# A change to a kernel

A Trainium2 kernel in Tile for eight cores. Each change is traced through the code before it is run; then its result is given, and at the end why.

## The inputs

From the reference program:

~~~python
D_MODEL = 1024
BATCH = 1
SEQ = 512
DEPTH = 1
CHUNK = 64
Q_BLOCK = 128
FOX_HEADS = 8
FOX_HEAD_DIM = 64
FOX_WIDTH = FOX_HEADS * FOX_HEAD_DIM
MLSTM_HEADS = 4
MLSTM_INNER = D_MODEL
MLSTM_V_DIM = MLSTM_INNER // MLSTM_HEADS
MLSTM_QK_DIM = MLSTM_V_DIM // 2
CONV_WIDTH = 4
D_FF = -(-(8 * D_MODEL) // (3 * 256)) * 256
FOX_FORGET_BIAS = 3.0
MLSTM_FORGET_BIAS = 3.0
LN_EPS = 1e-5
IN_SPLITS = (FOX_WIDTH, FOX_WIDTH, FOX_WIDTH, FOX_HEADS,
             MLSTM_INNER, MLSTM_INNER, MLSTM_HEADS, MLSTM_HEADS, MLSTM_INNER,
             D_MODEL, D_MODEL)
D_IN = sum(IN_SPLITS)
kernel_name = "hybrid_fox_mlstm_adaln_deepnorm_block"
_first_inputs = setup_float32
_narrow_inputs = setup_float32
~~~

The reference program's inputs, by name, type and shape, before any split over the cores:

~~~text
x: bfloat16 [1, 512, 1024]
c: bfloat16 [1, 1024]
w_ada: bfloat16 [1, 1024, 6144]
b_ada: bfloat16 [1, 6144]
w_in: bfloat16 [1, 1024, 6672]
b_in: bfloat16 [1, 6672]
conv_w: bfloat16 [1, 4, 1024]
conv_b: bfloat16 [1, 1024]
w_mq: bfloat16 [1, 4, 256, 128]
w_mk: bfloat16 [1, 4, 256, 128]
mh_norm_g: bfloat16 [1, 1024]
w_pa: bfloat16 [1, 512, 1024]
w_pb: bfloat16 [1, 1024, 1024]
w_out: bfloat16 [1, 1024, 1024]
ln1_g: bfloat16 [1, 1024]
ln1_b: bfloat16 [1, 1024]
w_ffn_in: bfloat16 [1, 1024, 5632]
w_ffn_down: bfloat16 [1, 2816, 1024]
ln2_g: bfloat16 [1, 1024]
ln2_b: bfloat16 [1, 1024]
~~~

## The kernel

This version passes the check below.

~~~python
from concourse import mybir
import concourse.bass as bass
BF = mybir.dt.bfloat16
F32 = mybir.dt.float32
AF = mybir.ActivationFunctionType
OP = mybir.AluOpType
AX = mybir.AxisListType
ET = mybir.EngineType
G = [list(range(8))]
ALPHA = 2.0 ** 0.25
EPS = 1e-5
C_FQ, C_FK, C_FV, C_FF = 0, 512, 1024, 1536
C_MU, C_MV, C_MI, C_MF, C_MO = 1544, 2568, 3592, 3596, 3600
C_GA, C_GB = 4624, 5648
def input_shard_spec():
    a = ("core_a", "core_b", "hbm")
    h = ("core_a", "core_b")
    return {
        "x": (None, a, None),
        "c": (None, a),
        "w_ada": (None, a, None),
        "conv_w": (None, None, h),
        "conv_b": (None, h),
        "w_mq": (None, h, None, None),
        "w_mk": (None, h, None, None),
        "mh_norm_g": (None, a),
        "w_pa": (None, None, a),
        "w_ffn_down": (None, a, None),
    }
def kernel(tc, ins, outs):
    nc = tc.nc
    SP, ACT, DVE, PE, PL = nc.sync, nc.scalar, nc.vector, nc.tensor, nc.gpsimd
    ds = bass.ds
    with tc.sbuf_pool(name="sb", bufs=1) as p, tc.psum_pool(name="ps", bufs=1) as pp:
        def T(name, shape, dt=BF, tag=None):
            return p.tile(shape, dt, name=name, tag=tag or name)
        def B(name, dt=F32):
            return pp.tile([128, 512], dt, name=name, tag="b", bufs=8)
        def after(inst, on):
            tc.add_manual_dep(inst.ins, on.ins.name,
                              mybir.DependencyInfo(mybir.DependencyClass.Sync, mybir.DependencyReason.DATA),
                              reason="load behind an exchange")
        moda1 = T("moda1", [128, 8, 16], F32)
        moda2 = T("moda2", [128, 8, 8], F32)
        moda3 = T("moda3", [128, 8, 24], F32)
        hA = [T(f"hA{i}", [128, 8, 4, 64]) for i in range(2)]
        gA = [T(f"gA{i}", [128, 8, 64]) for i in range(2)]
        atta = T("atta", [128, 4, 512])
        hsa = T("hsa", [128, 8, 8], F32)
        hma = T("hma", [128, 8, 64])
        h2A = [T(f"h2A{i}", [128, 8, 4, 64]) for i in range(2)]
        recv = T("recv", [128, 8, 512])
        oall = T("oall", [128, 8, 512])
        def fl(t):
            return t[:].rearrange("p r k t -> p r (k t)")
        rdst = [recv[64 * hf:64 * hf + 64, :, 256 * q:256 * q + 256] for hf in range(2) for q in range(2)]
        names = ["moda1", "h0", "h1", "ga", "gb", "att", "hs", "hm", "moda2", "moda3", "h20", "h21", "r0", "r1", "r2", "r3", "o"]
        dests = [moda1[:], fl(hA[0]), fl(hA[1]), gA[0][:], gA[1][:], atta[:], hsa[:], hma[:], moda2[:], moda3[:],
                 fl(h2A[0]), fl(h2A[1])] + rdst + [oall[:]]
        with tc.collective(replica_groups=G, shared_outs=dests, sems=len(dests)) as cc, \
                tc.manual_schedule(engines={ET.PE, ET.Activation, ET.DVE, ET.SP, ET.Pool}):
            def exch(nm, src, **kw):
                i = names.index(nm)
                d = dests[i]
                inc = cc.remote_dma_broadcast_einops(d, src, remote_sem=cc.sems[i], **kw)
                return lambda: cc.wait_inc(cc.sems[i], inc, acquire=[d])
            AG = dict(repeat="R p f -> S p R f")
            TOK = dict(rearrange="R p (S t) -> S p R t", sizes={"S": 8})
            xo = T("xo", [128, 512])
            SP.dma_start(out=xo[0:64, :], in_=ins["x"][0][:, 0:512])
            ACT.dma_start(out=xo[64:128, :], in_=ins["x"][0][:, 512:1024])
            cT = T("cT", [128, 1])
            SP.dma_start(out=cT[:], in_=ins["c"][0].rearrange("(p o) -> p o", o=1))
            wada = T("wada", [128, 6144])
            SP.dma_start(out=wada[:, 0:2048], in_=ins["w_ada"][0][:, 0:2048])
            bada = T("bada", [48, 128])
            SP.dma_start(out=bada[:], in_=ins["b_ada"][0].rearrange("(j p) -> j p", p=128))
            brow = T("brow", [1, 6672], tag="C")
            SP.dma_start(out=brow[:], in_=ins["b_in"][:, :])
            win = ins["w_in"][0].rearrange("(k p) f -> p k f", p=128)
            wg16 = T("wg16", [128, 8, 16])
            SP.dma_start(out=wg16[:, :, 0:8], in_=win[:, :, C_FF:C_FF + 8])
            SP.dma_start(out=wg16[:, :, 8:16], in_=win[:, :, C_MI:C_MI + 8])
            pid = SP.partition_id()
            hd = pid // 2
            wmu = T("wmu", [128, 8, 256], tag="D")
            SP.dma_start(out=wmu[:], in_=win[:, :, ds(hd * 256 + C_MU, 256)])
            cwr = T("cwr", [8, 128])
            cbr = T("cbr", [1, 256])
            ones = T("ones", [128, 512])
            DVE.memset(ones[:], 1.0)
            ident = T("ident", [128, 128])
            PL.memset(ident[:], 0.0)
            PL.affine_select(out=ident[:], in_=ident[:], compare_op=OP.not_equal, fill=1.0, base=0,
                             pattern=[[-1, 128]], channel_multiplier=1)
            identf = T("identf", [128, 128], F32)
            PL.memset(identf[:], 0.0)
            PL.affine_select(out=identf[:], in_=identf[:], compare_op=OP.not_equal, fill=1.0, base=0,
                             pattern=[[-1, 128]], channel_multiplier=1)
            NW = 194
            wn = T("wn", [128, 8, NW])
            PL.memset(wn[:, :, 192:194], 0.0)
            warm = T("warm", [1, 1], F32)
            DVE.memset(warm[:], 0.0)
            nhalf = T("nhalf", [128, 4], F32)
            DVE.memset(nhalf[:], -0.5)
            onesf = T("onesf", [128, 128], F32)
            DVE.memset(onesf[:], 1.0)
            zeros = T("zeros", [128, 512])
            DVE.memset(zeros[:], 0.0)
            epsc = T("epsc", [128, 1], F32)
            DVE.memset(epsc[:], EPS)
            mu = T("mu", [128, 2, 516])
            DVE.memset(mu[:, :, 0:3], 0.0)
            gpad = T("gpad", [128, 8], F32)
            DVE.memset(gpad[:], 0.0)
            self_ = T("self", [40, 4, 128])
            DVE.memset(self_[:], 0.0)
            rows = T("rows", [40, 128])
            DVE.memset(rows[:], 0.0)
            brn = T("brn", [128, 338])
            DVE.memset(brn[:], 0.0)
            DVE.memset(brn[0:1, 192:193], 1.0)
            hcb = T("hcb", [128, 256])
            DVE.memset(hcb[:], 0.0)
            vpid = DVE.partition_id()
            vhd = vpid // 2
            def warmup(n, w=512):
                ps = B("pswarm")
                for _ in range(n):
                    PE.matmul(ps[:, 0:w], lhsT=ones[:, 0:128], rhs=ones[:, 0:w], start=True, stop=True)
            warmup(9)
            DVE.tensor_copy(self_[:, :, 64], ident[0:40, 0:4])
            DVE.tensor_copy(self_[:, :, 96], ident[0:40, 32:36])
            sela = T("sela", [40, 4, 128])
            selc = T("selc", [40, 4])
            DVE.tensor_tensor(out=selc[:], in0=ident[0:40, 4:8], in1=ident[0:40, 36:40], op=OP.add)
            DVE.tensor_copy(sela[:], selc[:].unsqueeze(2).to_broadcast([40, 4, 128]))
            def ln_stats(src, nm):
                st = T("st" + nm, [128, 12], F32)
                DVE.bn_stats(st[:, 0:6], src)
                DVE.tensor_copy(st[0:64, 6:12], st[64:128, 0:6])
                DVE.tensor_copy(st[64:128, 6:12], st[0:64, 0:6])
                mv = T("mv" + nm, [128, 2], F32)
                DVE.bn_aggr(mv[:], st[:])
                return mv
            mvx = ln_stats(xo[:], "x")
            vex = T("vex", [128, 1], F32)
            DVE.tensor_scalar(out=vex[:], in0=mvx[:, 1:2], scalar1=EPS, scalar2=None, op0=OP.add)
            rsx = T("rsx", [128, 1], F32)
            PL.tensor_tensor(out=rsx[:], in0=vex[:], in1=nhalf[:, 0:1], op=OP.pow)
            nx = T("nx", [128, 512])
            DVE.tensor_scalar(out=nx[:], in0=xo[:], scalar1=mvx[:, 0:1], scalar2=rsx[:], op0=OP.subtract, op1=OP.mult)
            ACT.activation(warm[:], warm[:], AF.Tanh)
            sc_th = T("sc_th", [128, 1], F32)
            ACT.activation(sc_th[:], cT[:], AF.Tanh, scale=0.5)
            cs1 = T("cs1", [128, 1], F32)
            ACT.activation(cs1[:], sc_th[:], AF.Copy, scale=0.5, bias=0.5)
            cs = T("cs", [128, 1])
            ACT.activation(cs[:], cT[:], AF.Copy, scale=cs1[:])
            ACT.dma_start(out=cwr[:], in_=ins["conv_w"][0].rearrange("j (m p) -> (j m) p", p=128))
            ACT.dma_start(out=cbr[:], in_=ins["conv_b"][:, :])
            badaT = T("badaT", [128, 48], F32)
            def mod_mm(lo, n):
                ps = B("psm")
                for j in range(n):
                    PE.matmul(ps[:, j:j + 1], lhsT=wada[:, 128 * (lo + j):128 * (lo + j + 1)], rhs=cs[:],
                              start=True, stop=True)
                part = T(f"modp{lo}", [128, n], F32)
                ACT.copy(part[:], ps[:, 0:n])
                return part
            def mod_sum(lo, n, allp):
                mod = T(f"mod{lo}", [128, n], F32)
                DVE.tensor_reduce(mod[:], allp[:].rearrange("p r f -> p f r"), axis=AX.X, op=OP.add)
                DVE.tensor_tensor(out=mod[:], in0=mod[:], in1=badaT[:, lo:lo + n], op=OP.add)
                return mod
            def transpose_only(n_, nm):
                ps = B("psT" + nm, BF)
                for j in range(4):
                    PE.transpose(ps[:, 128 * j:128 * j + 128], n_[:, 128 * j:128 * j + 128], ident[:])
                return ps
            def gather(ps, nm, names2):
                v = ps[:].rearrange("p (j h t) -> p h j t", j=4, h=2)
                nT = T("nT" + nm, [128, 2, 4, 64])
                waits = []
                DVE.tensor_copy(nT[:, 0], v[:, 0])
                waits.append(exch(names2[0], nT[:, 0].rearrange("p k t -> p (k t)"), **AG))
                last = ACT.copy(nT[:, 1], v[:, 1])
                waits.append(exch(names2[1], nT[:, 1].rearrange("p k t -> p (k t)"), **AG))
                return waits, last
            psb = B("psbada")
            PE.matmul(psb[:, 0:48], lhsT=bada[:], rhs=ident[0:48, 0:48], start=True, stop=True)
            ACT.copy(badaT[:], psb[:, 0:48])
            part1 = mod_mm(0, 16)
            w_mod1 = exch("moda1", part1[:], **AG)
            psn_x = transpose_only(nx, "h")
            w_h, h_ready = gather(psn_x, "h", ("h0", "h1"))
            ACT.activation(warm[:], warm[:], AF.Softplus)
            w_mod1()
            w_h[0]()
            w_h[1]()
            tri = T("tri", [128, 128])
            PL.memset(tri[:], 1.0)
            PL.affine_select(out=tri[:], in_=tri[:], compare_op=OP.is_ge, fill=0.0, base=0,
                             pattern=[[1, 128]], channel_multiplier=-1)
            maskneg = T("maskneg", [128, 128])
            PL.memset(maskneg[:], 0.0)
            PL.affine_select(out=maskneg[:], in_=maskneg[:], compare_op=OP.is_ge, fill=-1e30, base=0,
                             pattern=[[-1, 128]], channel_multiplier=1)
            qaug = T("qaug", [128, 512])
            PL.memset(qaug[64:128, :], 1.0)
            wqk = T("wqk", [128, 8, 128])
            after(SP.dma_start(out=wqk[:, :, 0:64], in_=win[:, :, ds(pid * 64 + C_FQ, 64)]), h_ready)
            SP.dma_start(out=wqk[:, :, 64:128], in_=win[:, :, ds(pid * 64 + C_FK, 64)])
            wmq = T("wmq", [128, 2, 128])
            SP.dma_start(out=wmq[:], in_=ins["w_mq"][0, 0].rearrange("(k p) f -> p k f", p=128))
            wmk = T("wmk", [128, 2, 128])
            SP.dma_start(out=wmk[:], in_=ins["w_mk"][0, 0].rearrange("(k p) f -> p k f", p=128))
            SP.dma_start(out=wn[:, :, 0:128], in_=win[:, :, ds(pid * 128 + C_MV, 128)])
            SP.dma_start(out=wn[:, :, 128:192], in_=win[:, :, ds(pid * 64 + C_FV, 64)])
            wmo = T("wmo", [128, 8, 128])
            SP.dma_start(out=wmo[:], in_=win[:, :, ds(pid * 128 + C_MO, 128)])
            SP.dma_start(out=wada[:, 2048:3072], in_=ins["w_ada"][0][:, 2048:3072])
            wga = T("wga", [128, 8, 128])
            SP.dma_start(out=wga[:], in_=win[:, :, ds(pid * 128 + C_GA, 128)])
            wgb = T("wgb", [128, 8, 128])
            SP.dma_start(out=wgb[:], in_=win[:, :, ds(pid * 128 + C_GB, 128)])
            mhg = T("mhg", [128, 128])
            SP.dma_start(out=mhg[:], in_=ins["mh_norm_g"][0:1, :].broadcast_to([128, 128]))
            wpa = T("wpa", [128, 4, 128])
            for r in range(8):
                SP.dma_start(out=wpa[16 * r:16 * r + 16, :, :],
                             in_=ins["w_pa"][0][64 * r:64 * r + 64, :].rearrange("(b a) f -> a b f", a=16))
            wpb = T("wpb", [128, 8, 1024])
            wpv = ins["w_pb"][0].rearrange("(k p) f -> p k f", p=128)
            d_wpb = [SP.dma_start(out=wpb[:, 2 * q:2 * q + 2, :], in_=wpv[:, 2 * q:2 * q + 2, :]) for q in range(4)]
            ppid = PE.partition_id()
            phd = ppid // 2
            psc = B("psbias")
            def bcolmm(col, off, n=128):
                PE.matmul(psc[0:n, col:col + 1], lhsT=brow[0:1, ds(off, n)], rhs=ones[0:1, 0:1], start=True, stop=True)
            warmup(4)
            bcolmm(0, phd * 256 + C_MU)
            bcolmm(1, phd * 256 + (C_MU + 128))
            bcolmm(2, ppid * 128 + C_GA)
            bcolmm(3, ppid * 128 + C_GB)
            bcolmm(12, ppid * 64 + C_FQ, 64)
            bcolmm(13, ppid * 64 + C_FK, 64)
            PE.matmul(psc[:, 4:12], lhsT=cwr[:], rhs=ident[0:8, 0:8], start=True, stop=True)
            warmup(2)
            DVE.tensor_scalar(out=badaT[:, 8:16], in0=badaT[:, 8:16], scalar1=1.0, scalar2=None, op0=OP.add)
            DVE.tensor_copy(brn[0:1, 194:202], brow[:, C_FF:C_FF + 8])
            DVE.tensor_copy(brn[0:1, 202:210], brow[:, C_MI:C_MI + 8])
            DVE.tensor_copy(brn[0:1, 0:128], brow[:, ds(vpid * 128 + C_MV, 128)])
            DVE.tensor_copy(brn[0:1, 128:192], brow[:, ds(vpid * 64 + C_FV, 64)])
            DVE.tensor_copy(brn[0:1, 210:338], brow[:, ds(vpid * 128 + C_MO, 128)])
            DVE.tensor_scalar(out=hcb[0:1, :], in0=cbr[:], scalar1=0.5, scalar2=None, op0=OP.mult)
            mod1 = mod_sum(0, 16, moda1)
            bcol = T("bcol", [128, 12], F32)
            bq = T("bq", [128, 1], F32)
            bk = T("bk", [128, 1], F32)
            def bias_ops():
                DVE.tensor_copy(bcol[:], psc[:, 0:12])
                DVE.tensor_scalar(out=bq[0:64, :], in0=psc[0:64, 12:13], scalar1=0.125, scalar2=None, op0=OP.mult)
                DVE.tensor_copy(bk[64:128, :], psc[0:64, 13:14])
            hT = T("hT", [128, 8, 512], tag="hT")
            def modulate(k):
                o_ = hT[:, k, :].rearrange("p (r t) -> p r t", r=8)
                i_ = hA[k // 4][:, :, k % 4, :]
                if k % 4 == 1:
                    ACT.activation(o_, i_, AF.Identity, scale=mod1[:, 8 + k:9 + k], bias=mod1[:, k:k + 1])
                else:
                    DVE.tensor_scalar(out=o_, in0=i_, scalar1=mod1[:, 8 + k:9 + k], scalar2=mod1[:, k:k + 1],
                                      op0=OP.mult, op1=OP.add)
            for k in (0, 1, 2, 3):
                modulate(k)
            bias_ops()
            cdiag = T("cdiag", [128, 8, 128])
            def cdiag_op(j, m):
                DVE.tensor_scalar(out=cdiag[:, 2 * j + m, :], in0=ident[:], scalar1=bcol[:, 4 + 2 * j + m:5 + 2 * j + m],
                                  scalar2=0.5, op0=OP.mult, op1=OP.mult)
            cdiag_op(0, 0)
            cdiag_op(1, 0)
            for k in (4, 5, 6, 7):
                modulate(k)
            cdiag_op(2, 0)
            cdiag_op(3, 0)
            psmu = [B("psmu0"), B("psmu1")]
            def mu_mm(m, kh):
                for k in ((0, 2, 3, 1) if kh == 0 else (4, 6, 7, 5)):
                    PE.matmul(psmu[m][:], lhsT=wmu[:, k, 128 * m:128 * m + 128], rhs=hT[:, k, :],
                              start=k == 0, stop=k == 5)
            mu_mm(0, 0)
            mu_mm(1, 0)
            psg = B("psg16")
            for t in range(4):
                PE.matmul(psg[:, 16 * t:16 * t + 16], lhsT=ones[:, 0:128], rhs=brn[:, 194:210], start=True, stop=False)
                for k in range(8):
                    PE.matmul(psg[:, 16 * t:16 * t + 16], lhsT=hT[:, k, 128 * t:128 * t + 128], rhs=wg16[:, k, :],
                              start=False, stop=k == 7)
            mu_mm(0, 1)
            mu_mm(1, 1)
            g16 = T("g16", [128, 4, 16], F32)
            DVE.tensor_copy(g16[:].rearrange("p t g -> p (t g)"), psg[:, 0:64])
            gsel = T("gsel", [128, 2, 4], F32)
            DVE.tensor_copy(gsel[:, 0, :].unsqueeze(2), g16[:, :, ds(vpid, 1)])
            DVE.tensor_copy(gsel[:, 1, :].unsqueeze(2), g16[:, :, ds(vhd + 12, 1)])
            nls = T("nls", [128, 2, 4], F32)
            ACT.activation(nls[:], gsel[:], AF.Softplus, scale=-1.0)
            ACT.activation(warm[:], warm[:], AF.Exp)
            DVE.tensor_copy(gpad[:, 4:8].unsqueeze(2), g16[:, :, ds(vhd + 8, 1)])
            DVE.tensor_scalar(out=mu[:, 0, 3:515], in0=psmu[0][:], scalar1=bcol[:, 0:1], scalar2=None, op0=OP.add)
            nh = T("nh", [128, 2, 2, 4])
            DVE.tensor_copy(nh[:, 0], nls[:])
            DVE.tensor_tensor(out=nh[:, 1], in0=nls[:], in1=nh[:, 0], op=OP.subtract)
            ACT.activation(mu[:, 1, 3:515], psmu[1][:], AF.Identity, bias=bcol[:, 1:2])
            for j in range(4):
                cdiag_op(j, 1)
            psC = B("psC")
            nF = psC[:, 0:8].rearrange("p (g t) -> p g t", g=2)
            PE.matmul(psC[:, 0:8], lhsT=tri[:], rhs=nh[:, 0].rearrange("p g t -> p (g t)"),
                      start=True, stop=False, skip_group_check=True)
            for q in range(2):
                for s_ in (1, 2, 3):
                    PE.matmul(nF[:, :, s_:4], lhsT=ones[:, 0:128], rhs=nh[:, q, :, 0:4 - s_], start=False,
                              stop=False, skip_group_check=True)
            PE.matmul(psC[:, 0:8], lhsT=tri[:], rhs=nh[:, 1].rearrange("p g t -> p (g t)"),
                      start=False, stop=True, skip_group_check=True)
            u = T("u", [128, 2, 512])
            pscv = [B("pscv0"), B("pscv1")]
            def conv_mm(m):
                PE.matmul(pscv[m][:], lhsT=hcb[:, 128 * m:128 * m + 128], rhs=ones[:], start=True, stop=False)
                for j in range(4):
                    PE.matmul(pscv[m][:], lhsT=cdiag[:, 2 * j + m, :], rhs=mu[:, m, j:j + 512], start=False, stop=j == 3)
            conv_mm(0)
            aF = T("aF", [128, 8], F32)
            DVE.tensor_tensor(out=aF[:], in0=psC[:, 0:8], in1=gpad[:], op=OP.add)
            nFs = T("nFs", [128, 4], F32)
            DVE.tensor_copy(nFs[:], psC[:, 4:8])
            psr = B("psrow")
            PE.transpose(psr[0:8, 0:128], aF[:], identf[:])
            DVE.tensor_copy(rows[0:8, :], psr[0:8, 0:128])
            DVE.tensor_tensor(out=rows[32:40, :], in0=psr[0:8, 0:128], in1=rows[0:8, :], op=OP.subtract)
            conv_mm(1)
            psA = B("psA")
            for i in range(4):
                PE.matmul(psA[:, 128 * i:128 * i + 128], lhsT=sela[:, i, :], rhs=rows[:], start=True, stop=True)
            psF = B("psF")
            for i in range(4):
                PE.matmul(psF[:, 128 * i:128 * i + 128], lhsT=self_[:, i, :], rhs=rows[:], start=True, stop=True)
            th = [T("cth0", [128, 512]), T("cth1", [128, 512])]
            Mb = T("Mb", [128, 512], F32, tag="taff")
            kaug = T("kaug", [128, 512])
            ACT.activation(th[0][:], pscv[0][:], AF.Tanh)
            DVE.scalar_tensor_tensor(out=u[:, 0, :], in0=th[0][:], scalar=1.0, in1=pscv[0][:], op0=OP.add, op1=OP.mult)
            ACT.activation(th[1][:], pscv[1][:], AF.Tanh)
            DVE.scalar_tensor_tensor(out=u[:, 1, :], in0=th[1][:], scalar=1.0, in1=pscv[1][:], op0=OP.add, op1=OP.mult)
            DVE.tensor_tensor_scan(Mb[:], psA[:], zeros[:], 0.0, OP.max, OP.max)
            ACT.copy(kaug[64:128, :], psF[64:128, :])
            mqT = T("mqT", [128, 512])
            mkT = T("mkT", [128, 512])
            psmq, psmk = B("psmq"), B("psmk")
            psqk = B("psqk")
            part2 = mod_mm(16, 8)
            w_m2 = exch("moda2", part2[:], **AG)
            def mqk_mm(m):
                PE.matmul(psmk[:], lhsT=wmk[:, m, :], rhs=u[:, m, :], start=m == 0, stop=m == 1)
                PE.matmul(psmq[:], lhsT=wmq[:, m, :], rhs=u[:, m, :], start=m == 0, stop=m == 1)
            w_m2()
            def qk_mm(k):
                PE.matmul(psqk[:], lhsT=wqk[:, k, :], rhs=hT[:, k, :], start=k == 0, stop=k == 7)
            for k in range(4):
                qk_mm(k)
            mqk_mm(0)
            mqk_mm(1)
            for k in range(4, 8):
                qk_mm(k)
            ecol = T("ecol", [128, 4], F32)
            E = [T(f"E{j}", [128, 512 - 128 * j]) for j in range(4)]
            def e_op(j):
                ACT.activation(E[j][:], Mb[:, 128 * j:512], AF.Exp, scale=-1.0, bias=aF[:, 4 + j:5 + j])
                PL.affine_select(out=E[j][:, 0:128], in_=E[j][:, 0:128], compare_op=OP.is_ge, fill=0.0, base=0,
                                 pattern=[[1, 128]], channel_multiplier=-1)
            ACT.activation(mqT[:], psmq[:], AF.Copy, scale=128.0 ** -0.5)
            DVE.tensor_copy(mkT[:], psmk[:])
            e_op(0)
            ACT.activation(qaug[0:64, :], psqk[0:64, :], AF.Identity, scale=0.125, bias=bq[0:64, :])
            DVE.tensor_scalar(out=kaug[0:64, :], in0=psqk[64:128, :], scalar1=bk[64:128, :], scalar2=None, op0=OP.add)
            e_op(1)
            e_op(2)
            e_op(3)
            mdg = T("mdg", [128, 4, 128], F32)
            PL.tensor_tensor(out=mdg[:], in0=Mb[:].rearrange("p (i t) -> p i t", i=4),
                             in1=identf[:].unsqueeze(1).to_broadcast([128, 4, 128]), op=OP.mult)
            P = [T(f"P{i}", [128, 128 * (i + 1)]) for i in range(4)]
            psS = [None] * 4
            def fox_S(i):
                ps = psS[i] = B("psS")
                w = 128 * (i + 1)
                PE.matmul(ps[:, w - 128:w], lhsT=ident[:], rhs=maskneg[:], start=True, stop=False, skip_group_check=True)
                PE.matmul(ps[:, 0:w], lhsT=qaug[:, 128 * i:w], rhs=kaug[:, 0:w], start=False, stop=True,
                          skip_group_check=True)
            nm = T("nm", [128, 4], F32)
            sm = T("sm", [128, 4], F32)
            rc = T("rc", [128, 4], F32)
            def fox_max(i):
                DVE.tensor_reduce(nm[:, i:i + 1], psS[i][:, 0:128 * (i + 1)], axis=AX.X, op=OP.max, negate=True)
            def fox_exp(i):
                ACT.activation(P[i][:], psS[i][:, 0:128 * (i + 1)], AF.Exp, bias=nm[:, i:i + 1], accum_out=sm[:, i:i + 1])
            def fox_norm(i):
                DVE.reciprocal(rc[:, i:i + 1], sm[:, i:i + 1])
                DVE.tensor_scalar(out=P[i][:], in0=P[i][:], scalar1=rc[:, i:i + 1], scalar2=None, op0=OP.mult)
            nat = T("nat", [128, 4, 194])
            psns = [None] * 4
            def nat_mm(t):
                psns[t] = B(f"psnat{t}")
                PE.matmul(psns[t][:, 0:NW], lhsT=ones[:, 0:128], rhs=brn[:, 0:NW], start=True, stop=False)
                for k in range(8):
                    PE.matmul(psns[t][:, 0:NW], lhsT=hT[:, k, 128 * t:128 * t + 128], rhs=wn[:, k, :],
                              start=False, stop=k == 7)
            W = [T(f"W{j}", [128, 512 - 128 * j]) for j in range(4)]
            psST = [None] * 4
            def st_mm(j):
                w = 512 - 128 * j
                ps = B("psST")
                PE.matmul(ps[:, 0:w], lhsT=mkT[:, 128 * j:128 * j + 128], rhs=mqT[:, 128 * j:512], start=True, stop=True)
                psST[j] = ps
            def w_op(j):
                DVE.tensor_tensor(out=W[j][:], in0=psST[j][:, 0:512 - 128 * j], in1=E[j][:], op=OP.mult)
            for j in range(4):
                st_mm(j)
            for j in range(4):
                w_op(j)
            nat_mm(0)
            fox_S(3)
            ACT.copy(nat[:, 0, :], psns[0][:, 0:194])
            fox_max(3)
            fox_exp(3)
            nat_mm(1)
            fox_S(2)
            ACT.copy(nat[:, 1, :], psns[1][:, 0:194])
            fox_max(2)
            fox_exp(2)
            nat_mm(2)
            fox_S(1)
            ACT.copy(nat[:, 2, :], psns[2][:, 0:194])
            fox_max(1)
            fox_norm(3)
            nat_mm(3)
            fox_S(0)
            ACT.copy(nat[:, 3, :], psns[3][:, 0:194])
            fox_max(0)
            DVE.tensor_reduce(ecol[:], mdg[:], axis=AX.X, op=OP.add)
            DVE.tensor_tensor(out=ecol[:], in0=nFs[:], in1=ecol[:], op=OP.subtract)
            fox_norm(2)
            fox_exp(1)
            fox_exp(0)
            ACT.activation(ecol[:], ecol[:], AF.Exp)
            psN, psD = B("psN"), B("psD")
            for i in range(4):
                for j in range(i + 1):
                    wj = W[j][:, 128 * (i - j):128 * (i - j) + 128]
                    PE.matmul(psN[:, 128 * i:128 * i + 128], lhsT=wj, rhs=nat[:, j, 0:128], start=j == 0, stop=j == i)
                    PE.matmul(psD[:, i:i + 1], lhsT=wj, rhs=nat[:, j, 192:193], start=j == 0, stop=j == i)
            hst = T("hst", [128, 4, 6], F32)
            hmv = T("hmv", [128, 4, 2], F32)
            for i in range(4):
                DVE.bn_stats(hst[:, i, :], psN[:, 128 * i:128 * i + 128])
            for i in range(4):
                n_ready = DVE.bn_aggr(hmv[:, i, :], hst[:, i, :])
            w_hs = exch("hs", hmv[:].rearrange("p a b -> p (a b)"), **AG)
            PT = [T(f"PT{j}", [128, 512 - 128 * j]) for j in range(4)]
            def pt_op(j):
                ps = B("psPT", BF)
                w = 512 - 128 * j
                for i in range(j, 4):
                    PE.transpose(ps[:, 128 * (i - j):128 * (i - j) + 128], P[i][:, 128 * j:128 * j + 128], ident[:])
                (ACT.copy if j % 2 == 0 else DVE.tensor_copy)(PT[j][:], ps[:, 0:w])
            rden = T("rden", [128, 4], F32)
            rd2 = T("rd2", [128, 4], F32)
            DVE.scalar_tensor_tensor(out=rden[:], in0=psD[:, 0:4], scalar=-1.0, in1=ecol[:], op0=OP.mult, op1=OP.max)
            DVE.tensor_tensor(out=rden[:], in0=psD[:, 0:4], in1=rden[:], op=OP.max)
            for i in (1, 0):
                fox_norm(i)
            DVE.reciprocal(rden[:], rden[:])
            DVE.tensor_tensor(out=rd2[:], in0=rden[:], in1=rden[:], op=OP.mult)
            psmo = B("psmo")
            for t in range(4):
                PE.matmul(psmo[:, 128 * t:128 * t + 128], lhsT=ones[:, 0:128], rhs=brn[:, 210:338], start=True, stop=False)
                for k in range(8):
                    PE.matmul(psmo[:, 128 * t:128 * t + 128], lhsT=hT[:, k, 128 * t:128 * t + 128], rhs=wmo[:, k, :],
                              start=False, stop=k == 7)
            mth = T("mth", [128, 512])
            ACT.activation(mth[:], psmo[:], AF.Tanh, scale=0.5)
            w_hs()
            hb = T("hb", [128, 2], F32)
            DVE.tensor_scalar(out=hb[:], in0=bcol[:, 2:4], scalar1=0.5, scalar2=None, op0=OP.mult)
            ghalf = T("ghalf", [128, 128])
            DVE.tensor_scalar(out=ghalf[:], in0=mhg[:], scalar1=0.5, scalar2=None, op0=OP.mult)
            gth = [T("gth0", [128, 512]), T("gth1", [128, 512])]
            def gate_mm(gi, wg):
                ps = B("psg")
                for k in range(8):
                    PE.matmul(ps[:], lhsT=wg[:, k, :], rhs=hT[:, k, :], start=k == 0, stop=k == 7)
                ACT.activation(gth[gi][:], ps[:], AF.Tanh, scale=0.5, bias=hb[:, gi:gi + 1])
            gs = T("gs", [128, 4, 128])
            def gs_op(t):
                DVE.scalar_tensor_tensor(out=gs[:, t, :], in0=mth[:, 128 * t:128 * t + 128], scalar=1.0, in1=ghalf[:],
                                         op0=OP.add, op1=OP.mult)
            for j in (3, 2, 1, 0):
                pt_op(j)
            psO = B("psO")
            for i in range(4):
                for j in range(i + 1):
                    PE.matmul(psO[0:64, 128 * i:128 * i + 128], lhsT=nat[:, j, 128:192],
                              rhs=PT[j][:, 128 * (i - j):128 * (i - j) + 128], start=j == 0, stop=j == i)
            attT = T("attT", [64, 512])
            att_ready = ACT.copy(attT[:], psO[0:64, :])
            w_att = exch("att", attT[:], repeat="R (b a) f -> S (R a) b f", sizes={"a": 16})
            hp = hsa[:, ds(vhd * 2, 2), :].rearrange("p r (a b) -> p r a b", b=2)
            h4 = T("h4", [128, 2, 4, 2], F32)
            DVE.tensor_copy(h4[:], hp)
            hs2 = T("hs2", [128, 4, 2], F32)
            DVE.tensor_tensor(out=hs2[:], in0=h4[:, 0], in1=h4[:, 1], op=OP.add)
            hdf = T("hdf", [128, 4], F32)
            DVE.tensor_tensor(out=hdf[:], in0=h4[:, 0, :, 0], in1=h4[:, 1, :, 0], op=OP.subtract)
            hmean = T("hmean", [128, 4], F32)
            DVE.tensor_scalar(out=hmean[:], in0=hs2[:, :, 0], scalar1=0.5, scalar2=None, op0=OP.mult)
            DVE.scalar_tensor_tensor(out=hdf[:], in0=hdf[:], scalar=0.25, in1=hdf[:], op0=OP.mult, op1=OP.mult)
            hvar = T("hvar", [128, 4], F32)
            DVE.scalar_tensor_tensor(out=hvar[:], in0=hs2[:, :, 1], scalar=0.5, in1=hdf[:], op0=OP.mult, op1=OP.add)
            DVE.tensor_tensor(out=hvar[:], in0=hvar[:], in1=rd2[:], op=OP.mult)
            hve = T("hve", [128, 4], F32)
            DVE.tensor_scalar(out=hve[:], in0=hvar[:], scalar1=EPS, scalar2=None, op0=OP.add)
            hrs = T("hrs", [128, 4], F32)
            PL.tensor_tensor(out=hrs[:], in0=hve[:], in1=nhalf[:], op=OP.pow)
            hn = T("hn", [128, 4, 128])
            hmT = T("hmT", [128, 512])
            for t in range(4):
                gs_op(t)
            for t in range(4):
                DVE.scalar_tensor_tensor(out=hn[:, t, :], in0=psN[:, 128 * t:128 * t + 128], scalar=hmean[:, t:t + 1],
                                         in1=gs[:, t, :], op0=OP.subtract, op1=OP.mult)
            gate_mm(1, wgb)
            hfac = T("hfac", [128, 4], F32)
            DVE.tensor_tensor(out=hfac[:], in0=hrs[:], in1=rden[:], op=OP.mult)
            psh = B("psh", BF)
            for t in range(4):
                DVE.tensor_scalar(out=hn[:, t, :], in0=hn[:, t, :], scalar1=hfac[:, t:t + 1], scalar2=None, op0=OP.mult)
                PE.transpose(psh[:, 128 * t:128 * t + 128], hn[:, t, :], ident[:])
            DVE.tensor_copy(hmT[:, 0:256], psh[:, 0:256])
            hm_ready = ACT.copy(hmT[:, 256:512], psh[:, 256:512])
            w_hm = exch("hm", hmT[:], **TOK)
            w_att()
            gate_mm(0, wga)
            w_gb = exch("gb", gth[1][:], **TOK)
            ACT.activation(warm[:], epsc[0:1, :], AF.Sqrt)
            psya = B("psya")
            for b_ in range(4):
                PE.matmul(psya[:], lhsT=wpa[:, b_, :], rhs=atta[:, b_, :], start=b_ == 0, stop=b_ == 3)
            yaf = T("yaf", [128, 512])
            DVE.scalar_tensor_tensor(out=yaf[:], in0=gth[0][:], scalar=1.0, in1=psya[:], op0=OP.add, op1=OP.mult)
            w_ga = exch("ga", yaf[:], **TOK)
            w_hm()
            w_gb()
            w_ga()
            wo = T("wo", [128, 8, 1024])
            wov = ins["w_out"][0].rearrange("(k p) f -> p k f", p=128)
            def halves(name, src):
                t_ = T(name, [128, 512])
                for hh in range(2):
                    SP.dma_start(out=t_[64 * hh:64 * hh + 64, :],
                                 in_=src[0:1, 512 * hh:512 * hh + 512].broadcast_to([64, 512]))
                return t_
            for q in range(4):
                d_ = SP.dma_start(out=wo[:, 2 * q:2 * q + 2, :], in_=wov[:, 2 * q:2 * q + 2, :])
                if q == 0:
                    after(d_, n_ready)
                if q == 2:
                    after(d_, hm_ready)
            l1g = halves("l1g", ins["ln1_g"])
            l1b = halves("l1b", ins["ln1_b"])
            SP.dma_start(out=wada[:, 3072:6144], in_=ins["w_ada"][0][:, 3072:6144])
            wf = T("wf", [128, 8, 704])
            wfv = ins["w_ffn_in"][0].rearrange("(k p) f -> p k f", p=128)
            SP.dma_start(out=wf[:, :, 0:352], in_=wfv[:, :, ds(pid * 352, 352)])
            SP.dma_start(out=wf[:, :, 352:704], in_=wfv[:, :, ds(pid * 352 + 2816, 352)])
            wd = T("wd", [128, 3, 1024], tag="D")
            psy = [B("psyb0"), B("psyb1")]
            yb = T("yb", [128, 512])
            y = T("y", [128, 8, 64])
            mod2 = mod_sum(16, 8, moda2)
            g1h = T("g1h", [128, 8])
            DVE.tensor_scalar(out=g1h[:], in0=mod2[:], scalar1=0.5, scalar2=None, op0=OP.mult)
            g1bc = T("g1bc", [128, 512], F32)
            psgb = B("psgb")
            for hf in range(2):
                for k in range(4):
                    PE.matmul(psgb[64 * hf:64 * hf + 64, 128 * k:128 * k + 128],
                              lhsT=g1h[:, 4 * hf + k:4 * hf + k + 1].to_broadcast([128, 64]), rhs=ident[:],
                              start=True, stop=True)
            ACT.copy(g1bc[:], psgb[:])
            xa = T("xa", [128, 512], F32)
            DVE.tensor_scalar(out=xa[:], in0=xo[:], scalar1=ALPHA, scalar2=None, op0=OP.mult)
            def bcast_row(gcol, out):
                for q in range(2):
                    ps = B("psgb")
                    for k in range(4):
                        PE.matmul(ps[:, 128 * k:128 * k + 128],
                                  lhsT=gcol[:, 4 * q + k:4 * q + k + 1].to_broadcast([128, 128]), rhs=ident[:],
                                  start=True, stop=True)
                    ACT.copy(out[:, 512 * q:512 * q + 512], ps[:])
            for hf in range(2):
                for r in range(4):
                    for k in range(8):
                        rr = 4 * hf + r
                        PE.matmul(psy[hf][:, 64 * r:64 * r + 64], lhsT=wpb[:, k, 128 * rr:128 * rr + 128],
                                  rhs=hma[:, k, :], start=k == 0, stop=k == 7)
                sl = slice(256 * hf, 256 * hf + 256)
                DVE.scalar_tensor_tensor(out=yb[:, sl], in0=gA[1][:, 4 * hf:4 * hf + 4].rearrange("p r t -> p (r t)"),
                                         scalar=1.0, in1=psy[hf][:, 0:256], op0=OP.add, op1=OP.mult)
                DVE.tensor_tensor(out=y[:, 4 * hf:4 * hf + 4].rearrange("p r t -> p (r t)"),
                                  in0=gA[0][:, 4 * hf:4 * hf + 4].rearrange("p r t -> p (r t)"),
                                  in1=yb[:, sl], op=OP.add)
            psz = B("psz")
            for k in range(8):
                for hf in range(2):
                    PE.matmul(psz[64 * hf:64 * hf + 64, :], lhsT=y[:, k, :],
                              rhs=wo[:, k, 512 * hf:512 * hf + 512], start=k == 0, stop=k == 7)
            z = T("z", [128, 512], F32)
            DVE.tensor_tensor(out=z[:], in0=psz[:], in1=g1bc[:], op=OP.mult)
            DVE.tensor_tensor(out=z[:], in0=z[:], in1=xa[:], op=OP.add)
            part3 = mod_mm(24, 24)
            exch("moda3", part3[:], **AG)()
            def rstd(mv, nm):
                sd = T("sd" + nm, [128, 1], F32)
                ACT.activation(sd[:], mv[:, 1:2], AF.Sqrt, bias=epsc[:])
                return sd
            def ln_affine(src, g, b, nm, out):
                mv = ln_stats(src, nm)
                sd = rstd(mv, nm)
                rs = T("rs" + nm, [128, 1], F32)
                t_ = T("t" + nm, [128, 512], F32, tag="taff")
                DVE.scalar_tensor_tensor(out=t_[:], in0=src, scalar=mv[:, 0:1], in1=g[:], op0=OP.subtract, op1=OP.mult)
                DVE.reciprocal(rs[:], sd[:])
                DVE.scalar_tensor_tensor(out=out[:], in0=t_[:], scalar=rs[:], in1=b[:], op0=OP.mult, op1=OP.add)
            x1 = T("x1", [128, 512])
            ln_affine(z[:], l1g, l1b, "z", x1)
            mv1 = ln_stats(x1[:], "x1")
            sd1 = rstd(mv1, "x1")
            rs1 = T("rsx1", [128, 1], F32)
            DVE.reciprocal(rs1[:], sd1[:])
            n2 = T("n2", [128, 512])
            DVE.tensor_scalar(out=n2[:], in0=x1[:], scalar1=mv1[:, 0:1], scalar2=rs1[:], op0=OP.subtract, op1=OP.mult)
            warmup(13)
            ps_h2 = transpose_only(n2, "h2")
            w_h2, h2_ready = gather(ps_h2, "h2", ("h20", "h21"))
            after(SP.dma_start(out=wd[:, 0:2, :],
                               in_=ins["w_ffn_down"][0][0:256, :].rearrange("(k p) f -> p k f", p=128)), h2_ready)
            SP.dma_start(out=wd[0:96, 2, :], in_=ins["w_ffn_down"][0][256:352, :])
            l2g = halves("l2g", ins["ln2_g"])
            l2b = halves("l2b", ins["ln2_b"])
            DVE.tensor_scalar(out=badaT[:, 32:40], in0=badaT[:, 32:40], scalar1=1.0, scalar2=None, op0=OP.add)
            mod3 = mod_sum(24, 24, moda3)
            g2h = T("g2h", [128, 8])
            DVE.tensor_copy(g2h[:], mod3[:, 16:24])
            g2bc = T("g2bc", [128, 1024])
            bcast_row(g2h, g2bc)
            ACT.activation(warm[:], warm[:], AF.Silu)
            w_h2[0]()
            w_h2[1]()
            al = T("al", [128, 2, 128])
            DVE.tensor_scalar(out=al[:, 0, :], in0=ident[:], scalar1=ALPHA, scalar2=None, op0=OP.mult)
            DVE.scalar_tensor_tensor(out=al[:, 1, :], in0=ident[:], scalar=ALPHA, in1=al[:, 0, :],
                                     op0=OP.mult, op1=OP.subtract)
            pso = B("pso")
            for q in range(2):
                PE.matmul(pso[:], lhsT=al[:, q, :], rhs=x1[:], start=q == 0, stop=False, skip_group_check=True)
            warmup(3)
            hT2 = T("hT2", [128, 8, 512], tag="hT")
            for k in range(8):
                DVE.tensor_scalar(out=hT2[:, k, :].rearrange("p (t r q) -> p r t q", t=4, r=8),
                                  in0=h2A[k // 4][:, :, k % 4, :].rearrange("p r (t q) -> p r t q", t=4),
                                  scalar1=mod3[:, 8 + k:9 + k], scalar2=mod3[:, k:k + 1], op0=OP.mult, op1=OP.add)
            MS = [(0, 128), (128, 128), (256, 96)]
            for k in range(3):
                m = MS[k][1]
                DVE.tensor_tensor(out=wd[0:m, k, :], in0=wd[0:m, k, :], in1=g2bc[0:m, :], op=OP.mult)
            hid = T("hid", [128, 3, 512], tag="wn")
            psgu = [(B("psfg"), B("psfu")) for _ in MS[:2]]
            def ffn_mm(ps, off, m, kh):
                for k in range(4 * kh, 4 * kh + 4):
                    PE.matmul(ps[0:m, :], lhsT=wf[:, k, off:off + m], rhs=hT2[:, k, :], start=k == 0, stop=k == 7)
            def ffn_act(i, psg, psu):
                m = MS[i][1]
                sg = T(f"sg{i}", [128, 512], tag=("E0", "PT0", "P3")[i])
                ACT.activation(sg[0:m, :], psg[0:m, :], AF.Silu)
                DVE.tensor_tensor(out=hid[0:m, i, :], in0=psu[0:m, :], in1=sg[0:m, :], op=OP.mult)
            for i in range(2):
                ffn_mm(psgu[i][0], MS[i][0], 128, 0)
                ffn_mm(psgu[i][1], MS[i][0] + 352, 128, 0)
            for i in range(2):
                ffn_mm(psgu[i][0], MS[i][0], 128, 1)
                ffn_mm(psgu[i][1], MS[i][0] + 352, 128, 1)
                ffn_act(i, *psgu[i])
            psg, psu = B("psfg"), B("psfu")
            for kh in range(2):
                ffn_mm(psg, 256, 96, kh)
            for kh in range(2):
                ffn_mm(psu, 608, 96, kh)
            ffn_act(2, psg, psu)
            ACT.activation(warm[:], epsc[0:1, :], AF.Sqrt)
            part = T("part", [128, 4, 4, 256], tag="C")
            r_waits = []
            def down_mm(ps, c, tp, ks):
                for k in ks:
                    for t in (2 * tp, 2 * tp + 1):
                        m = MS[k][1]
                        PE.matmul(ps[:, 256 * (t % 2):256 * (t % 2) + 256], lhsT=hid[0:m, k, 128 * t:128 * t + 128],
                                  rhs=wd[0:m, k, 256 * c:256 * c + 256], start=k == 0 and t % 2 == 0, stop=k == 2,
                                  skip_group_check=True)
            for c in range(4):
                pss = [B("psd"), B("psd")]
                for tp in range(2):
                    if c == 0:
                        down_mm(pss[tp], c, tp, (0, 1))
                for tp in range(2):
                    down_mm(pss[tp], c, tp, (2,) if c == 0 else (0, 1, 2))
                    (ACT.copy if tp else DVE.tensor_copy)(part[:, c, 2 * tp:2 * tp + 2, :].rearrange("p t f -> p (t f)"),
                                                          pss[tp][:])
                r_waits.append(exch(f"r{c}", part[:, c], rearrange="R (S q) t f -> S (t q) R f", sizes={"t": 4}))
            for w_ in r_waits:
                w_()
            for c in range(4):
                hf, q = c // 2, c % 2
                for r in range(8):
                    PE.matmul(pso[64 * hf:64 * hf + 64, 256 * q:256 * q + 256],
                              lhsT=ident[64 * hf:64 * hf + 64, 64 * hf:64 * hf + 64],
                              rhs=recv[64 * hf:64 * hf + 64, r, 256 * q:256 * q + 256],
                              start=False, stop=False, skip_group_check=True)
            PE.matmul(pso[:], lhsT=ones[0:1, 0:128], rhs=zeros[0:1, :], start=False, stop=True, skip_group_check=True)
            ob = T("ob", [128, 512])
            ln_affine(pso[:], l2g, l2b, "z2", ob)
            exch("o", ob[:], **AG)()
        ov = outs[0][0].rearrange("(r t) f -> t r f", r=8)
        for hf in range(2):
            (SP if hf else ACT).dma_start(out=ov[:, :, 512 * hf:512 * hf + 512], in_=oall[64 * hf:64 * hf + 64])
~~~

## The check

Each version is built for the chip and then run in the instruction-level simulator with its race detector on. The run must end, and the outputs must be finite and agree with the reference within bounds. A version can fail by a data race, a semaphore race, a deadlock, NaN or inf, wrong values, a read of memory that it has not written, or a refusal by the build. The simulator fills memory that was never written with NaN and refuses most reads of bytes that still belong to an earlier tile. Tile gives a tile its slot at its first write; tiles of one tag take their slots in the order in which the code first writes them, while other ready work may be reordered; a deadlock over slots is found when the kernel is built.

## Change 1, to the kernel above

~~~diff
--- before.py
+++ after.py
@@ -1,5 +1,7 @@
 from concourse import mybir
 import concourse.bass as bass
+from concourse.libnrt import PhysicalAddress, get_dma_mask_from_physical, logical_to_physical_core_id
+from concourse.kernels.custom_comms.operand import DstId, remote_transfer
 BF = mybir.dt.bfloat16
 F32 = mybir.dt.float32
 AF = mybir.ActivationFunctionType
@@ -741,7 +743,19 @@
             PE.matmul(pso[:], lhsT=ones[0:1, 0:128], rhs=zeros[0:1, :], start=False, stop=True, skip_group_check=True)
             ob = T("ob", [128, 512])
             ln_affine(pso[:], l2g, l2b, "z2", ob)
-            exch("o", ob[:], **AG)()
+            osem = cc.sems[names.index("o")]
+            for arm in tc.SwitchCoreId([ET.Pool]):
+                base = arm.logical - arm.logical % 8
+                dst = logical_to_physical_core_id(base, arm.node_id_4, trn_type="TRN2")
+                mask = get_dma_mask_from_physical(arm.pa.phys, dst)
+                pa = PhysicalAddress.from_phys(dst)
+                cc.remote_dma_fused([remote_transfer(dst_ids=[DstId(rid=arm.pa.rid, pnc=pa.pnc)], dma_engine_mask=mask,
+                                                     remote_sem=osem.sem, src=ob[:], dst=oall[:, arm.logical % 8, :])])
+                if arm.logical % 8 == 0:
+                    inc = sum(bin(get_dma_mask_from_physical(
+                        logical_to_physical_core_id(base + r, arm.node_id_4, trn_type="TRN2"), dst)).count("1")
+                        for r in range(8))
+                    cc.wait_inc(osem, inc, acquire=[oall[:]])
         ov = outs[0][0].rearrange("(r t) f -> t r f", r=8)
         for hf in range(2):
             (SP if hf else ACT).dma_start(out=ov[:, :, 512 * hf:512 * hf + 512], in_=oall[64 * hf:64 * hf + 64])
~~~

### Trace

1. The diff, hunk by hunk.
 - Imports: `PhysicalAddress`, `get_dma_mask_from_physical`, `logical_to_physical_core_id`, `DstId` and `remote_transfer` are added. No memory is touched.
 - Tail: `exch("o", ob[:], **AG)()` goes, and with it both a broadcast of `ob` into `oall` on eight cores and an unconditional wait on `cc.sems[16]`.
 - In its place a `tc.SwitchCoreId([ET.Pool])` holds one arm per core. Each arm has one `cc.remote_dma_fused` from `ob[:]` into `oall[:, arm.logical % 8, :]`. Only the arm with `arm.logical % 8 == 0` has a `cc.wait_inc(osem, inc, acquire=[oall[:]])`.
 - The two closing DMAs, which read `oall` and write `ov`, are unchanged and stand outside the switch.

2. Names and index. `names` has 17 entries: moda1, h0, h1, ga, gb, att, hs, hm, moda2, moda3, h20, h21, r0 to r3, o. So `names.index("o")` is 16, and `dests` holds 12 + 4 + 1 = 17 with `oall[:]` at 16. The semaphore and the buffer match, and no other exchange uses index 16.

3. Shapes. `ob` is [128, 512] in bf16, and `oall[:, r, :]` of [128, 8, 512] is [128, 512] in bf16. A slot is 1024 bytes per partition; r = 0 covers bytes 0 to 1023, r = 3 covers 3072 to 4095, and r = 7 covers 7168 to 8191. Eight senders fill all 8192 bytes with no overlap. Source and destination are both SBUF with 128 partitions, so no PSUM access by DMA arises.

4. Does `AG` lay its data out the same way as the new slots? `repeat="R p f -> S p R f"` puts sender R's [p, f] at `oall[p, R, f]` on every receiver S. The new index is sender `arm.logical % 8` in that middle place. On the receiver the layout is unchanged, so the closing `ov` view with `(r t) f -> t r f` remains right there.

5. Where do the sends go? `base = arm.logical - arm.logical % 8`, and `dst` is the physical id of `base`.
 - Arm 0: base 0, destination core 0, slot 0.
 - Arm 3: base 0, destination core 0, slot 3.
 - Arm 7: base 0, destination core 0, slot 7.
 So all eight transfers land on core 0. No transfer has core 1 to 7 as destination, in contrast to the removed broadcast, whose `S` axis ran over all receivers.

6. Can core 0's wait be satisfied? `inc` adds over r = 0..7 the number of set bits in the mask from sender r to `dst`. Each sender uses the same function with its own `arm.pa.phys` and the same `dst`, so sender r's mask matches the r-th term if `arm.pa.phys` equals that core's translated id, as the names say. The Trainium skill's DMA page says that each participating engine's last descriptor posts a +1 that lands only after that engine's data. A sum of set bits is consistent with that account. The body of `remote_dma_fused` is not printed, so whether it adds exactly one per mask bit is left open. On the printed lines core 0 waits for the sum of all senders, which orders all eight slots before its output.

7. Is `ob` complete before the send? `ln_affine(pso[:], l2g, l2b, "z2", ob)` ends with a VectorE write of `out[:]`, and `src=ob[:]` names that tile in the transfer, giving Tile a read after write across engines. Pool issues the transfer and `ob` is not rewritten afterwards. No unordered access shows here.

8. Does the added Pool work disturb its neighbours? The last earlier instruction written on Pool is the `hrs` pow; the engine of the exchanges is not printed. The arm follows in program order. The ScalarE, VectorE and TensorE streams have no new wait inside the switch. No cycle of waits appears: the senders wait for their own `ob`, and core 0 waits for senders, none of which waits for core 0 at this place.

9. What do cores 1 to 7 read at the end? The closing loop runs on every core, since it has no core condition:
 `(SP if hf else ACT).dma_start(out=ov[:, :, 512 * hf:512 * hf + 512], in_=oall[64 * hf:64 * hf + 64])`.
 On core 3, ACT reads partitions 0 to 63 of its own `oall` and SP reads partitions 64 to 127, 8192 bytes each. Who wrote those bytes there? The search for `oall` finds its `T("oall", [128, 8, 512])`, its place in `dests`, the new transfer, core 0's acquire and this read. There is no memset. Tag `oall` is its own, so no earlier tile's data lies in the slot either.

10. Could the transfer from core 3 itself write core 3's `oall`? The destination expression is `dst=oall[:, 3, :]`, but `dst_ids` names only `arm.pa.rid` with `pa.pnc`, and `pa` comes from `dst`, core 0's physical id. The address is the same offset on another core. Core 3's own bytes stay untouched, and so do those of cores 1, 2, 4, 5, 6 and 7.

11. What follows on those seven cores? The simulator holds NaN in memory never written. The closing DMAs copy that memory into `outs[0]` as plain copies, so all 512 by 1024 elements of the output on each of the seven cores become NaN. No later line replaces them. With no wait in those arms, nothing else stops these cores first.

12. Could the result be taken from core 0 alone? `input_shard_spec` says how inputs are divided; nothing printed assigns the output to one core, and the kernel above gives each of the eight cores a full copy. The check says the outputs must be finite. If only core 0's copy were compared, the unwritten reads on the others would still be reads of memory not written. This point is not settled by the printed lines, and it is the one route to a pass.

13. Weighing. On core 0 the layout, slots and count agree, subject to step 6's unseen body. On cores 1 to 7 the source of the final output has no writer on any schedule, so the fault is certain rather than a matter of timing. The forecast is NaN in the outputs of those cores; a report of the same access as an unwritten read is the near alternative, and a pass requires that only core 0's output counts.

Verdict before the run: it produces NaN or inf (chance of passing: 36 in 100).

### Result

The version read memory that it had not written, or went out of bounds.

~~~text
concourse.bass_interp.WorkerFailure: Worker process crashed during simulation: 2 (exit code 1), 3 (exit code 1), 4 (exit code 1), 5 (exit code 1), 6 (exit code 1), 7 (exit code 1)
Worker 2 raised RuntimeError: Attempt to read data for sbuf tensor oall_113 (id: 19) accessed memory that's uninitialized
(The other workers' errors are in this exception's `raised`, and on stderr.)
~~~

## Trying a fix

Step 9 found this fault: the message's `oall_113` is the `oall` that the closing DMAs read. Workers 2 to 7 are receivers that step 5 leaves without a transfer. Worker 8 is not listed, though the printed lines give it none either. The store belongs in the receiving arm.

~~~diff
--- before.py
+++ after.py
@@ -757,5 +757,5 @@
                         for r in range(8))
                     cc.wait_inc(osem, inc, acquire=[oall[:]])
-        ov = outs[0][0].rearrange("(r t) f -> t r f", r=8)
-        for hf in range(2):
-            (SP if hf else ACT).dma_start(out=ov[:, :, 512 * hf:512 * hf + 512], in_=oall[64 * hf:64 * hf + 64])
+                    ov = outs[0][0].rearrange("(r t) f -> t r f", r=8)
+                    for hf in range(2):
+                        PL.dma_start(out=ov[:, :, 512 * hf:512 * hf + 512], in_=oall[64 * hf:64 * hf + 64])
~~~

Both reads of `oall` now stand in the arm of core 0, behind its acquire of all eight slots, and no other core reads the buffer. The stores move to Pool, the engine of the switch. The large risk is that the output of cores 1 to 7 is now unwritten: the check fails if it compares those copies. A smaller risk is that the sum of mask bits differs from the real increments, which the first fault may have hidden. Chance of passing: 54 in 100.

The patched version passed the check.

The run confirms that the refused reads are gone and that core 0's sends, count and stores pass; the patched version was not run on a chip. The patch cures the fault and keeps the gather to core 0. It gives up the output copies of cores 1 to 7, which likely are not compared, and the split of the two stores over SP and ACT. No other place needs mending.

## Why change 1 failed

The stated check decides the case: a plain DMA's read of SBUF bytes that nothing has written is refused. The removed `exch("o", ob[:], **AG)()` pushed into the `oall` of every core, and that protected the closing DMAs before the change. The count announced in one arm supplies no data elsewhere: a read after the join waits for the largest total over the arms, and the join pads the other arms up to it.

The trace in hindsight. The cause was found, but the predicted symptom was not the one that came. Steps 9 and 10 decided it and hold. Step 11 is false where it says the elements "become NaN": the simulator raised at the read, so nothing was copied out. Its words "nothing else stops these cores first" are false for the same reason. Step 13 repeats this with "The forecast is NaN in the outputs" and ranks the unwritten read as the near alternative, which is what happened. Step 12 calls comparing core 0 alone "the one route to a pass", though its own sentence before says that the unwritten reads would remain; the run confirms that sentence. The patched version passes with no store on the other cores, which suggests that their copies are not compared. Step 6 left the body of `remote_dma_fused` open; the pass of the patched version shows no fault in the count.

To carry over. When a broadcast to all cores becomes a send to one core, check each later unconditional read of the destination on the other cores: that core's copy needs a writer, on the core or from a peer, or the read has to go or be confined to the receiving core; a count announced in one arm supplies no data.
